# Second MLP matmul phase: SBUF pool placement, split accumulator and its load points, a deferred weight combination, and the DMA queue of the last activation stores

A Trainium2 kernel in Tile, reviewed for correctness before it was run.

## The reference

~~~python
import jax, jax.numpy as jnp
from jax import lax
import numpy as np
D_MODEL = 1024
BATCH = 1
SEQ = 1024
DEPTH = 1
GRID_W = 64
D_MIX = 2 * D_MODEL
SSM_HEADS = 16
SSM_HEAD_DIM = 64
D_SSM = SSM_HEADS * SSM_HEAD_DIM
SSM_GROUPS = 2
HEADS_PER_GROUP = SSM_HEADS // SSM_GROUPS
D_STATE = 128
D_CONV = 5
CHUNK = 128
CONV_DIM = D_SSM + 2 * SSM_GROUPS * D_STATE
NA_HEADS = 16
NA_HEAD_DIM = 64
D_NA = NA_HEADS * NA_HEAD_DIM
NA_MAX_ROWS = 8
NA_COLS = 16
D_FF = 4 * D_MODEL
PROJ_DIM = D_SSM + CONV_DIM + 2 * SSM_HEADS + 3 * D_NA
EPS = 1e-5
kernel_name = "hymba_ssd_natten_sqrelu_block"
def rmsnorm(x, w):
    xf = x.astype(jnp.float32)
    y = xf * lax.rsqrt(jnp.mean(xf * xf, axis=-1, keepdims=True) + EPS)
    return (y * w.astype(jnp.float32)).astype(x.dtype)
def depthwise_conv_centred(u, w, b):
    pad_l = (D_CONV - 1) // 2
    out = lax.conv_general_dilated(
        u, w.astype(u.dtype)[:, None, :], window_strides=(1,),
        padding=[(pad_l, D_CONV - 1 - pad_l)],
        dimension_numbers=("NWC", "WIO", "NWC"),
        feature_group_count=u.shape[-1])
    return out + b.astype(u.dtype)
def ssd_chunked(xdt, log_a, b_mat, c_mat):
    bsz, t = xdt.shape[:2]
    nc = t // CHUNK
    xc = xdt.astype(jnp.float32).reshape(bsz, nc, CHUNK, SSM_GROUPS, HEADS_PER_GROUP, SSM_HEAD_DIM)
    ac = log_a.astype(jnp.float32).reshape(bsz, nc, CHUNK, SSM_GROUPS, HEADS_PER_GROUP)
    bc = b_mat.astype(jnp.float32).reshape(bsz, nc, CHUNK, SSM_GROUPS, D_STATE)
    cc = c_mat.astype(jnp.float32).reshape(bsz, nc, CHUNK, SSM_GROUPS, D_STATE)
    a_cum = jnp.cumsum(ac, axis=2)
    seg = a_cum[:, :, :, None] - a_cum[:, :, None, :]
    lower = jnp.tril(jnp.ones((CHUNK, CHUNK), dtype=bool))[None, None, :, :, None, None]
    decay = jnp.exp(jnp.where(lower, seg, -jnp.inf))
    cb = jnp.einsum("bclgn,bcsgn->bclsg", cc, bc)
    y_diag = jnp.einsum("bclsge,bcsgep->bclgep", cb[..., None] * decay, xc)
    decay_to_end = jnp.exp(a_cum[:, :, -1:] - a_cum)
    chunk_states = jnp.einsum("bclgn,bclgep->bcgepn", bc, xc * decay_to_end[..., None])
    chunk_decay = jnp.exp(a_cum[:, :, -1])
    def step(h, inp):
        s_c, d_c = inp
        return d_c[..., None, None] * h + s_c, h
    h0 = jnp.zeros((bsz, SSM_GROUPS, HEADS_PER_GROUP, SSM_HEAD_DIM, D_STATE), jnp.float32)
    _, h_in = lax.scan(step, h0, (jnp.moveaxis(chunk_states, 1, 0), jnp.moveaxis(chunk_decay, 1, 0)))
    h_in = jnp.moveaxis(h_in, 0, 1)
    y_off = jnp.einsum("bclgn,bcgepn->bclgep", cc, h_in) * jnp.exp(a_cum)[..., None]
    return (y_diag + y_off).reshape(bsz, t, SSM_GROUPS, HEADS_PER_GROUP, SSM_HEAD_DIM)
def ssd_mixer(z, xbc, dt_raw, conv_w, conv_b, dt_bias_f, dt_bias_b, a_log_f, a_log_b, d_skip, norm_w):
    bsz, t, _ = xbc.shape
    xbc = jax.nn.silu(depthwise_conv_centred(xbc, conv_w, conv_b))
    xs, b_mat, c_mat = jnp.split(xbc, [D_SSM, D_SSM + SSM_GROUPS * D_STATE], axis=-1)
    xs = xs.astype(jnp.float32).reshape(bsz, t, SSM_GROUPS, HEADS_PER_GROUP, SSM_HEAD_DIM)
    b_mat = b_mat.reshape(bsz, t, SSM_GROUPS, D_STATE)
    c_mat = c_mat.reshape(bsz, t, SSM_GROUPS, D_STATE)
    dt_f_raw, dt_b_raw = jnp.split(dt_raw.astype(jnp.float32), 2, axis=-1)
    dt_f = jax.nn.softplus(dt_f_raw + dt_bias_f.astype(jnp.float32)).reshape(bsz, t, SSM_GROUPS, HEADS_PER_GROUP)
    dt_b = jax.nn.softplus(dt_b_raw + dt_bias_b.astype(jnp.float32)).reshape(bsz, t, SSM_GROUPS, HEADS_PER_GROUP)
    a_f = -jnp.exp(a_log_f.astype(jnp.float32)).reshape(SSM_GROUPS, HEADS_PER_GROUP)
    a_b = -jnp.exp(a_log_b.astype(jnp.float32)).reshape(SSM_GROUPS, HEADS_PER_GROUP)
    flip = lambda u: jnp.flip(u, axis=1)
    y_f = ssd_chunked(xs * dt_f[..., None], dt_f * a_f, b_mat, c_mat)
    y_b = flip(ssd_chunked(flip(xs * dt_b[..., None]), flip(dt_b * a_b), flip(b_mat), flip(c_mat)))
    y = y_f + y_b + d_skip.astype(jnp.float32).reshape(SSM_GROUPS, HEADS_PER_GROUP)[..., None] * xs
    gw = D_SSM // SSM_GROUPS
    g = y.reshape(bsz, t, SSM_GROUPS, gw) * jax.nn.silu(z.astype(jnp.float32)).reshape(bsz, t, SSM_GROUPS, gw)
    g = g * lax.rsqrt(jnp.mean(g * g, axis=-1, keepdims=True) + EPS)
    g = g * norm_w.astype(jnp.float32).reshape(SSM_GROUPS, gw)
    return g.reshape(bsz, t, D_SSM).astype(z.dtype)
def neighbourhood_attention(q, k, v, q_norm_w, k_norm_w, rpb):
    bsz, t, _ = q.shape
    rows = t // GRID_W
    kh = min(NA_MAX_ROWS, rows)
    q = rmsnorm(q.reshape(bsz, t, NA_HEADS, NA_HEAD_DIM), q_norm_w) * (NA_HEAD_DIM ** -0.5)
    k = rmsnorm(k.reshape(bsz, t, NA_HEADS, NA_HEAD_DIM), k_norm_w)
    qg = q.reshape(bsz, rows, GRID_W, NA_HEADS, NA_HEAD_DIM)
    kg = k.reshape(bsz, rows, GRID_W, NA_HEADS, NA_HEAD_DIM)
    vg = v.reshape(bsz, rows, GRID_W, NA_HEADS, NA_HEAD_DIM)
    col = jnp.arange(GRID_W)
    c0 = jnp.clip(col - NA_COLS // 2, 0, GRID_W - NA_COLS)
    col_win = c0[:, None] + jnp.arange(NA_COLS)
    col_rel = col_win - col[:, None] + (NA_COLS - 1)
    def row_block(i):
        r0 = jnp.clip(i - kh // 2, 0, rows - kh)
        q_i = lax.dynamic_index_in_dim(qg, i, axis=1, keepdims=False)
        k_rows = lax.dynamic_slice_in_dim(kg, r0, kh, axis=1)
        v_rows = lax.dynamic_slice_in_dim(vg, r0, kh, axis=1)
        k_win = k_rows[:, :, col_win]
        v_win = v_rows[:, :, col_win]
        row_rel = r0 + jnp.arange(kh) - i + (NA_MAX_ROWS - 1)
        bias = rpb[:, row_rel[None, :, None], col_rel[:, None, :]]
        s = jnp.einsum("bjhd,bajchd->bhjac", q_i, k_win).astype(jnp.float32) + bias.astype(jnp.float32)[None]
        p = jax.nn.softmax(s.reshape(bsz, NA_HEADS, GRID_W, kh * NA_COLS), axis=-1)
        p = p.reshape(bsz, NA_HEADS, GRID_W, kh, NA_COLS).astype(v.dtype)
        return jnp.einsum("bhjac,bajchd->bjhd", p, v_win)
    out = lax.map(row_block, jnp.arange(rows))
    return jnp.moveaxis(out, 0, 1).reshape(bsz, t, D_NA)
def hybrid_layer(x, norm_mix_w, w_in, conv_w, conv_b, dt_bias_fwd, dt_bias_bwd, a_log_fwd, a_log_bwd,
                 d_skip, ssm_norm_w, q_norm_w, k_norm_w, rel_pos_bias, w_out, norm_mlp_w, w_mlp_in, w_mlp_out):
    h = rmsnorm(x, norm_mix_w)
    proj = h @ w_in
    offs = np.cumsum([D_SSM, CONV_DIM, 2 * SSM_HEADS, D_NA, D_NA]).tolist()
    z, xbc, dt_raw, q, k, v = jnp.split(proj, offs, axis=-1)
    y_ssm = ssd_mixer(z, xbc, dt_raw, conv_w, conv_b, dt_bias_fwd, dt_bias_bwd,
                      a_log_fwd, a_log_bwd, d_skip, ssm_norm_w)
    y_na = neighbourhood_attention(q, k, v, q_norm_w, k_norm_w, rel_pos_bias)
    x = x + jnp.concatenate([y_ssm, y_na.astype(y_ssm.dtype)], axis=-1) @ w_out
    h = rmsnorm(x, norm_mlp_w)
    return x + jnp.square(jax.nn.relu(h @ w_mlp_in)) @ w_mlp_out
def setup_inputs(seed: int = 0) -> dict:
    key = jax.random.key(seed)
    ks = jax.random.split(key, 20)
    f32 = jnp.float32
    L = DEPTH
    nrm = lambda k, shape, s: jax.random.normal(k, shape, f32) * s
    dt0 = jnp.exp(jax.random.uniform(ks[4], (L, 2, SSM_HEADS), f32, np.log(1e-3), np.log(1e-1)))
    dt_bias = dt0 + jnp.log(-jnp.expm1(-dt0))
    a_log = jnp.log(jax.random.uniform(ks[5], (L, 2, SSM_HEADS), f32, 1.0, 16.0))
    return {
        "x": jax.random.normal(ks[0], (BATCH, SEQ, D_MODEL), f32),
        "norm_mix_w": 1.0 + nrm(ks[1], (L, D_MODEL), 0.02),
        "w_in": nrm(ks[2], (L, D_MODEL, PROJ_DIM), D_MODEL ** -0.5),
        "conv_w": nrm(ks[3], (L, D_CONV, CONV_DIM), D_CONV ** -0.5),
        "conv_b": nrm(ks[6], (L, CONV_DIM), 0.02),
        "dt_bias_fwd": dt_bias[:, 0],
        "dt_bias_bwd": dt_bias[:, 1],
        "a_log_fwd": a_log[:, 0],
        "a_log_bwd": a_log[:, 1],
        "d_skip": 1.0 + nrm(ks[7], (L, SSM_HEADS), 0.02),
        "ssm_norm_w": 1.0 + nrm(ks[8], (L, D_SSM), 0.02),
        "q_norm_w": 1.0 + nrm(ks[9], (L, NA_HEAD_DIM), 0.02),
        "k_norm_w": 1.0 + nrm(ks[10], (L, NA_HEAD_DIM), 0.02),
        "rel_pos_bias": nrm(ks[11], (L, NA_HEADS, 2 * NA_MAX_ROWS - 1, 2 * NA_COLS - 1), 0.1),
        "w_out": nrm(ks[12], (L, D_MIX, D_MODEL), D_MIX ** -0.5),
        "norm_mlp_w": 1.0 + nrm(ks[13], (L, D_MODEL), 0.02),
        "w_mlp_in": nrm(ks[14], (L, D_MODEL, D_FF), D_MODEL ** -0.5),
        "w_mlp_out": nrm(ks[15], (L, D_FF, D_MODEL), D_FF ** -0.5),
    }
def reference(x, norm_mix_w, w_in, conv_w, conv_b, dt_bias_fwd, dt_bias_bwd, a_log_fwd, a_log_bwd,
              d_skip, ssm_norm_w, q_norm_w, k_norm_w, rel_pos_bias, w_out, norm_mlp_w, w_mlp_in, w_mlp_out):
    for layer in range(DEPTH):
        x = hybrid_layer(x, norm_mix_w[layer], w_in[layer], conv_w[layer], conv_b[layer],
                         dt_bias_fwd[layer], dt_bias_bwd[layer], a_log_fwd[layer], a_log_bwd[layer],
                         d_skip[layer], ssm_norm_w[layer], q_norm_w[layer], k_norm_w[layer],
                         rel_pos_bias[layer], w_out[layer], norm_mlp_w[layer],
                         w_mlp_in[layer], w_mlp_out[layer])
    return x
_drawn_inputs = setup_inputs
def setup_inputs(seed=0):
    import zlib
    import numpy as np
    out = dict(_drawn_inputs(seed))
    spreads = {}
    factors = {'norm_mix_w': 2.885,
     'conv_b': 2.881,
     'd_skip': 8.0,
     'ssm_norm_w': 5.012,
     'q_norm_w': 8.0,
     'k_norm_w': 8.0,
     'rel_pos_bias': 6.867,
     'norm_mlp_w': 3.349}
    for name, (base, spread) in spreads.items():
        noise = np.random.default_rng([zlib.crc32(name.encode()), seed]).standard_normal(out[name].shape)
        drawn = base * np.exp(spread * noise) if base else spread * noise
        out[name] = __import__('jax').numpy.asarray(drawn.astype(out[name].dtype))
    for name, factor in factors.items():
        out[name] = (out[name] * factor).astype(out[name].dtype)
    return out
~~~

## The kernel before

This version passed the check below.

Parts that the change does not touch are left out, as marked.

~~~python
from contextlib import ExitStack
import numpy as np
import concourse.bass as bass
import concourse.tile as tile
from concourse import mybir
from concourse._compat import with_exitstack
F32 = mybir.dt.float32
F32R = mybir.dt.float32r
BF16 = mybir.dt.bfloat16
I32 = mybir.dt.int32
AF = mybir.ActivationFunctionType
ALU = mybir.AluOpType
PSUM = bass.MemoryType.PSUM
DRAM = bass.MemoryType.DRAM
P = 128
T = 1024
D = 1024
NT = T // P
KD = D // P
PROJ = 5664
OFF_Z, OFF_X, OFF_DT, OFF_Q, OFF_K, OFF_V = 0, 1024, 2560, 2592, 3616, 4640
DFF = 4096
EPS = 1e-5
NEG = -1.0e30
HD = 64
# ... lines 26 to 72 left out
):
    nc = tc.nc
    mul, add, sub = ALU.mult, ALU.add, ALU.subtract
    cp = ctx.enter_context(tc.tile_pool(name="cp", bufs=1))
    wp = ctx.enter_context(tc.tile_pool(name="wp", bufs=1))
    ps = ctx.enter_context(tc.tile_pool(name="ps", bufs=1, space=PSUM))
    dr = ctx.enter_context(tc.tile_pool(name="dr", bufs=1, space=DRAM))
    phase = {}
    def enter_phase(ph, i, mm, extra):
        phase["ps"] = ph.enter_context(
            tc.tile_pool(name=f"ps{i}", bufs=1, space=PSUM, reuse_waits="tile")
# ... lines 84 to 89 left out
        if extra:
            wx = ph.enter_context(tc.tile_pool(name=f"wx{i}", bufs=1, reuse_waits="tile"))
            phase["w"] += [wx] * extra
            phase["r"] += [wx]
    def ps_mm(name="mm"):
        return phase["ps"].tile([P, 512], F32, tag="mm", name=name, bufs=phase["mm"])
    def ps_tp(name="tp"):
        return ps.tile([P, 512], F32, tag="tp", name=name, bufs=2)
    def ps_s(name="s"):
        return ps.tile([P, 512], F32, tag="s", name=name, bufs=2)
    def ps_v(name="v"):
        return phase["ps"].tile([P, 512], F32, tag="v", name=name, bufs=phase["v"])
    q_dr = dr.tile([8, 4, HD, T], F32, name="q_dr")
    k_dr = dr.tile([2, 2, 4, P, T], F32, name="k_dr")
    v_dr = dr.tile([NT, P, 16, 2, HD], F32, name="v_dr")
    sz_dr = dr.tile([NT, P, D], F32, name="sz_dr")
    xs_dr = dr.tile([NT, P, D], F32, name="xs_dr")
    y1_dr = dr.tile([NT, P, D], F32, name="y1_dr")
    y_dr = dr.tile([NT, P, D], F32, name="y_dr")
    na_dr = dr.tile([NT, P, D], F32, name="na_dr")
    cum_dr = dr.tile([2, P, P], F32, name="cum_dr")
    t2_dr = dr.tile([16, 16, 8, 384], F32, name="t2_dr")
    t1_dr = dr.tile([16, 8, 31, 24], F32, name="t1_dr")
    ident = cp.tile([P, P], F32, name="ident")
    half = cp.tile([P, 8], F32, name="half")
    nc.gpsimd.memset(half, -0.5)
    def load_w(view, lo_eng, n=1024):
# ... lines 117 to 120 left out
        raw = rpool.tile(
            [P, 1024], F32, tag="wraw", name="wraw", bufs=phase["r"].count(rpool)
        )
        hi = pool.tile([P, 1024], F32R, tag="wh", name="wh", bufs=nb)
        lo = pool.tile([P, 1024], F32R, tag="wl", name="wl", bufs=nb)
# ... lines 126 to 155 left out
    def split_from_psum(hi, lo, src, scalar=None):
        if scalar is None:
            nc.scalar.activation(hi, src, AF.Copy)
            nc.vector.tensor_tensor(lo, src, hi.bitcast(F32), op=sub)
        else:
            nc.scalar.activation(hi, src, AF.Copy, scale=scalar)
            nc.vector.scalar_tensor_tensor(
# ... lines 163 to 169 left out
    def inv_rms(pool, ss, n, width, tag):
        r = pool.tile([P, width], F32, tag=tag, name=tag, bufs=2)
        nc.gpsimd.tensor_scalar(r, ss, 1.0 / n, EPS, op0=mul, op1=add)
        nc.gpsimd.tensor_tensor(r, r, half[:, 0:width], op=ALU.pow)
        return r
    def transpose_split(th, tl, t, hn):
        for g in range(2):
            pt = (ps_tp if g else ps_s)("ptn")
            for j in range(4):
                k = 4 * g + j
# ... lines 180 to 182 left out
            dst = (slice(None), slice(4 * g, 4 * g + 4), slice(t * P, (t + 1) * P))
            split_from_psum(th[dst], tl[dst], pt.rearrange("p (j t) -> p j t", j=4))
    with ExitStack() as ph:
        enter_phase(ph, 1, 3, 1)
        hp = ph.enter_context(tc.tile_pool(name="hp", bufs=1))
        hTh = hp.tile([P, KD, T], F32R, name="hTh")
        hTl = hp.tile([P, KD, T], F32R, name="hTl")
        sp = ph.enter_context(tc.tile_pool(name="sp", bufs=1, side="right"))
        bT = sp.tile([P, 2, T], F32, name="bT")
        cT = sp.tile([P, 2, T], F32, name="cT")
        bNh = sp.tile([P, NT, 2, P], F32R, name="bNh")
        bNl = sp.tile([P, NT, 2, P], F32R, name="bNl")
        acum = sp.tile([P, 2, NT, 16], F32, name="acum")
        c1 = sp.tile([P, 2, NT, 16], F32, name="c1")
        e1 = sp.tile([P, 2, NT, 16], F32, name="e1")
        ed = sp.tile([P, 2, NT, 16], F32, name="ed")
        wd = sp.tile([P, 2, NT, 16], F32, name="wd")
        dt = sp.tile([P, 2, NT, 16], F32, name="dt")
        rcol = cp.tile([P, NT], F32, name="rcol")
        with ExitStack() as p0:
            xp = p0.enter_context(tc.tile_pool(name="xp", bufs=2, side="right", reuse_waits="tile"))
            wb = xp.tile([P, D], F32, name="wb", bufs=1)
            ssq = xp.tile([P, NT], F32, name="ssq", bufs=1)
# ... lines 206 to 212 left out
            for t in range(NT):
                xt = xp.tile([P, D], F32, tag="xt", name="xt", bufs=6)
                xts.append(xt)
                hn = xp.tile([P, D], F32, tag="hn", name="hn", bufs=2)
                eng = nc.gpsimd if t in (2, 5) else nc.vector
                for h in range(2):
                    s = slice(h * 512, (h + 1) * 512)
# ... lines 220 to 242 left out
        prow = sp.tile([82, P], F32, name="prow", bufs=1)
# ... lines 244 to 251 left out
        pcol = cp.tile([P, 82], F32, name="pcol")
# ... lines 253 to 256 left out
        cst = sp.tile([P, 3, P], F32, name="cst")
        nc.sync.dma_start(cst, cst_d[:, P:].rearrange("p (a f) -> p a f", a=3))
        tri_f, tri_b, ones = (cst[:, i] for i in range(3))
        lmask = sp.tile([P, P], I32, name="lmask")
        nc.sync.dma_start(lmask, lmask_d)
        dsk = sp.tile([P, 16], F32, name="dsk")
# ... lines 263 to 268 left out
        with ExitStack() as p1:
            qp = p1.enter_context(tc.tile_pool(name="qp", bufs=2, side="right", reuse_waits="tile"))
            rrow = qp.tile([P, T], F32, name="rrow", bufs=1)
            for h in range(2):
                dg = qp.tile([P, 4, P], F32, tag="dg", name="dg", bufs=1)
# ... lines 274 to 282 left out
            def decays():
                wraw = qp.tile([P, KD, 32], F32, tag="smxr", name="wraw", bufs=1)
# ... lines 285 to 287 left out
                wdt = qp.tile([P, KD, 2, 32], F32R, tag="xn", name="wdt")
# ... lines 289 to 292 left out
                dtT = qp.tile([P, T], F32, tag="acc", name="dtT")
# ... lines 294 to 316 left out
                bias = qp.tile([P, 2, 16], F32, name="bias", bufs=1)
                nega = qp.tile([P, 2, 16], F32, name="nega", bufs=1)
# ... lines 319 to 323 left out
                def tmp(name):
                    return qp.tile(sm, F32, tag="sm" + name, name=name, bufs=1)
# ... lines 326 to 339 left out
                nc.vector.tensor_scalar(nega, nega, -1.0, None, op0=mul)
                tt = tmp("tt")
                nc.vector.tensor_scalar(tt, u, 2.0, None, op0=add)
                nc.vector.reciprocal(tt, tt)
                nc.vector.tensor_tensor(tt, tt, u, op=mul)
                t2 = tmp("t2")
                nc.vector.tensor_tensor(t2, tt, tt, op=mul)
                pl = tmp("pl")
                nc.vector.tensor_scalar(pl, t2, 1.0 / 17, None, op0=mul)
                for n in (15, 13, 11, 9, 7, 5, 3):
                    nc.vector.scalar_tensor_tensor(pl, pl, 1.0 / n, t2, op0=add, op1=mul)
                nc.vector.scalar_tensor_tensor(pl, pl, 1.0, tt, op0=add, op1=mul)
                nc.vector.tensor_scalar(xr, xr, 0.0, None, op0=ALU.max)
                nc.vector.scalar_tensor_tensor(dt, pl, 2.0, xr, op0=mul, op1=add)
# ... lines 354 to 372 left out
                cum = qp.tile([P, 256], F32, name="cum", bufs=1)
# ... lines 374 to 376 left out
            def xbc(fts):
                todo = []
                for ft in fts:
                    eng = nc.gpsimd if ft > 7 else nc.vector
                    get = early.get(ft) or load_w_col(w_in[0], OFF_X + ft * P, P, eng)
                    ub = qp.tile([P, T + 4], F32, tag="ub", name="ub")
# ... lines 383 to 397 left out
            def conv(ft, ub):
                def tap(k):
                    return pcol[:, k * 12 + ft : k * 12 + ft + 1]
                acc = qp.tile([P, T], F32, tag="acc", name="acc")
                nc.scalar.activation(
                    acc,
                    ub[:, 0:T],
                    AF.Identity,
# ... lines 406 to 408 left out
                for k in range(1, 5):
                    nc.vector.scalar_tensor_tensor(
                        acc, ub[:, k : k + T], tap(k), acc, op0=mul, op1=add
                    )
                dst = acc if ft < 8 else (bT, cT)[(ft - 8) // 2][:, ft % 2, :]
                nc.scalar.activation(dst, acc, AF.Silu)
                if ft >= 10:
                    return
                xn = qp.tile([P, NT, P], F32, tag="xn", name="xn") if ft < 8 else None
                for g in range(2):
# ... lines 419 to 427 left out
                    if ft < 8:
                        nc.scalar.copy(xn[:, 4 * g : 4 * g + 4, :], pv)
                    else:
                        s = (slice(None), slice(4 * g, 4 * g + 4), ft - 8)
                        split_from_psum(bNh[s], bNl[s], pv)
# ... lines 433 to 445 left out
            for g in range(2):
                get = load_w_nat(w_in[0], 0, KD, OFF_Z + 512 * g, nc.vector)
                for t in range(NT):
# ... lines 449 to 452 left out
                    zs = qp.tile([P, 512], F32, tag="zs", name="zs")
# ... lines 454 to 459 left out
        with ExitStack() as p2:
            qp = p2.enter_context(tc.tile_pool(name="qs", bufs=2, side="right", reuse_waits="tile"))
            zt = qp.tile([P, 192], F32, tag="y1", name="zt")
# ... lines 463 to 475 left out
            def decay_state(d, c, g, xw):
                prev = st[d][g]
                pS = ps_s("pS")
                xh = qp.tile([P, 512], F32R, tag="xh", name="xh", bufs=1)
                xl = qp.tile([P, 512], F32R, tag="xl", name="xl", bufs=1)
                nc.scalar.activation(xh, xw, AF.Copy)
                nc.vector.tensor_tensor(xl, xw, xh.bitcast(F32), op=sub)
                mm3(pS, bNh[:, c, g, :], bNl[:, c, g, :], xh, xl, True, True)
                new = prev and prev[0]
                if prev is None:
                    new = qp.tile([P, 512], F32, tag=f"st{d}{g}", name="st", bufs=1)
                    nc.vector.tensor_copy(new, pS)
                else:
                    dec = ed[:, d, c, 8 * g : 8 * g + 8]
                    nc.gpsimd.tensor_tensor(h8(new), h8(new), hb(dec), op=mul)
                    nc.vector.tensor_tensor(new, new, pS, op=add)
                sh = qp.tile([P, 512], F32R, tag=f"sh{g}", name="sh", bufs=1)
                sl = qp.tile([P, 512], F32R, tag=f"sl{g}", name="sl", bufs=1)
# ... lines 494 to 496 left out
            def carried(d, c, g):
                py = ps_s("py")
                ct = cT[:, g, c * P : (c + 1) * P]
                ch = qp.tile([P, P], F32R, tag="ch", name="ch", bufs=2)
                cl = qp.tile([P, P], F32R, tag="cl", name="cl", bufs=2)
# ... lines 502 to 504 left out
                yo = qp.tile([P, 512], F32, tag="yo", name="yo", bufs=1)
# ... lines 506 to 508 left out
            def gated(y1, c, g):
                gs = slice(g * 512, (g + 1) * 512)
                sz = qp.tile([P, 512], F32, tag="sz", name="sz")
                nc.sync.dma_start(sz, sz_dr[c, :, gs])
                nc.vector.tensor_tensor(y1, y1, sz, op=mul)
                ss = qp.tile([P, 1], F32, tag="ss", name="ss")
# ... lines 515 to 518 left out
            def backward(c, g):
                hs = slice(8 * g, 8 * g + 8)
                cs = slice(c * P, (c + 1) * P)
                xs = qp.tile([P, 512], F32, tag="xs", name="xs")
# ... lines 523 to 529 left out
                cd = qp.tile([P, 1], F32, tag="cd", name="cd")
# ... lines 531 to 533 left out
                cf = qp.tile([P, 8], F32, tag="cf", name="cf")
# ... lines 535 to 538 left out
                for q in range(2):
                    h0 = 8 * g + 4 * q
                    rb = qp.tile([P, 2, 4, P], F32, tag="rb", name="rb", bufs=2)
                    r0 = c * 16 + h0
                    nc.sync.dma_start(
                        rb.rearrange("p d h s -> p d (h s)"),
                        cum_dr[:, r0 : r0 + 4, :]
                        .rearrange("d h s -> d (h s)")
                        .partition_broadcast(P),
                    )
                    for d in range(2):
                        nc.gpsimd.tensor_tensor(
                            rb[:, d],
                            rb[:, d],
                            c1[:, d, c, h0 : h0 + 4].unsqueeze(2).broadcast_to([P, 4, P]),
                            op=sub,
                        )
                    nc.vector.copy_predicated(
                        rb[:, 0],
                        lmask.unsqueeze(1).broadcast_to([P, 4, P]),
                        rb[:, 1],
                    )
                    nc.scalar.activation(rb[:, 0], rb[:, 0], AF.Exp)
                    gm = rb[:, 0]
                    nc.vector.tensor_tensor(
                        gm, rb[:, 0], cb.unsqueeze(1).broadcast_to([P, 4, P]), op=mul
                    )
                    for j in range(4):
# ... lines 567 to 574 left out
                y1 = qp.tile([P, 512], F32, tag="y1", name="y1")
# ... lines 576 to 582 left out
                else:
                    if c > 0:
                        yf = qp.tile([P, 512], F32, tag="yo", name="yf", bufs=1)
# ... lines 586 to 588 left out
                if c > 0:
                    xw = qp.tile([P, 512], F32, tag="xw", name="xw", bufs=1)
                    nc.gpsimd.tensor_tensor(h8(xw), h8(xs), hb(wd[:, 1, c, hs]), op=mul)
                    decay_state(1, c, g, xw)
            def forward(c, g):
# ... lines 594 to 599 left out
                if c >= NT // 2:
                    y1 = qp.tile([P, 512], F32, tag="y1", name="y1")
# ... lines 602 to 604 left out
                if c < NT - 1:
                    xs = qp.tile([P, 512], F32, tag="xs", name="xs")
                    nc.sync.dma_start(xs, xs_dr[c, :, gs])
                    xw = qp.tile([P, 512], F32, tag="xw", name="xw", bufs=1)
# ... lines 609 to 622 left out
            def normed_split(pt, rt, w):
                qn = hp.tile([P, 512], F32, tag="qn", name="qn", bufs=2)
                nc.scalar.activation(qn, pt, AF.Square, scale=rt)
                ss = hp.tile([P, 8], F32, tag="sq", name="sq", bufs=2)
# ... lines 627 to 635 left out
                hl = hp.tile([P, 2, 512], F32R, tag="hl", name="hl", bufs=2)
                split_from_psum(hl[:, 0], hl[:, 1], tp, w)
                return hl.bitcast(F32).rearrange("f a (p t) -> f a p t", p=4)
            for g in range(2):
# ... lines 640 to 657 left out
                for b, pt, rt in qkv_proj(OFF_V, g):
                    hl = hp.tile([P, 8, 2, HD], F32R, tag="hl", name="hl", bufs=2)
                    split_from_psum(hl[:, :, 0], hl[:, :, 1], h8(pt), rt)
                    nc.scalar.dma_start(v_dr[b, :, 8 * g : 8 * g + 8], hl.bitcast(F32))
    ORD = (1, 2, 6, 5, 7, 3, 4)
# ... lines 663 to 666 left out
    def ring_tile(key, pools, tags, dts):
# ... lines 668 to 670 left out
        return [
            pool.tile([P, 1024], d, tag=t, name=t, bufs=pools.count(pool))
# ... lines 673 to 677 left out
    x2_dr = dr.tile([NT, P, D], F32, name="x2_dr")
    act_dr = [dr.tile([7, P, 4, 512], F32, name=f"act_dr{i}") for i in range(4)]
    x2s = ExitStack()
    x2p = x2s.enter_context(tc.tile_pool(name="x2p", bufs=1, reuse_waits="tile"))
    x2 = x2p.tile([P, NT, D], F32, name="x2")
    b0s = ExitStack()
    with ExitStack() as ph:
        enter_phase(ph, 2, 2, 0)
        b0 = b0s.enter_context(
            tc.tile_pool(name="b0", bufs=2, side="right", reuse_waits="tile")
        )
        pa = ExitStack()
        yp, cb, yt, b1, ap = (
            pa.enter_context(
                tc.tile_pool(name=n, bufs=2, side="right", reuse_waits="tile")
# ... lines 693 to 695 left out
        nam = cb.tile([P, 7 * P], F32, name="nam", bufs=1)
# ... lines 697 to 700 left out
        def w_out_part(part, yt):
            for f in range(4 * part + len(yt), 4 * part + 4):
                yl = yp.tile([P, T], F32R, tag="yl", name="yl", bufs=4)
                yh = yp.tile([P, T], F32R, tag="yh", name="yh", bufs=4)
                yf = yl.bitcast(F32)
                if f < 8:
# ... lines 707 to 719 left out
                    for h in range(2):
# ... lines 721 to 723 left out
                        )
                else:
                    nc.sync.dma_start(yf, na_dr[f - 8])
                    split_na(yh, yl, yf, nc.gpsimd)
# ... lines 728 to 745 left out
        def fill(n=1):
            while filler and n:
                try:
                    next(filler[0])
# ... lines 750 to 752 left out
        def load_qkv(p):
            bp = (b0, b1)[p % 2]
            q = bp.tile([P, 2, T], F32R, tag="q", name="q", bufs=1)
            nc.sync.dma_start(q.bitcast(F32), q_dr[p].rearrange("(h a) d t -> (a d) h t", h=2))
            k = bp.tile([P, 2, T], F32R, tag="k", name="k", bufs=1)
# ... lines 758 to 761 left out
            kl = bp.tile([P, 2 - p % 2, T], F32R, tag="kl", name="kl", bufs=1)[:, 0]
            nc.sync.dma_start(kl.bitcast(F32), k_dr[p // 4, 1, p % 4])
            v = bp.tile([P, NT, 2, P], F32R, tag="v", name="v", bufs=1)
# ... lines 765 to 770 left out
        def bias_for(h):
            if h % 2 == 0:
                raw = cb.tile([P, 2, 384], F32, tag="braw", name="braw", bufs=1)
# ... lines 774 to 777 left out
            mb = cb.tile([P, 7 * P], F32, tag="mb", name="mb")
# ... lines 779 to 788 left out
        pth = ap.tile([P, NT, 3, P], F32R, name="pth", bufs=1)
        ptl = ap.tile([P, NT, 3, P], F32R, name="ptl", bufs=1)
        def attend(hh, mb, q, k, kl, v, yT):
            hp = slice(HD * hh, HD * hh + HD)
            nmx = ap.tile([P, 8], F32, tag="nmx", name="nmx")
            den = ap.tile([P, 8], F32, tag="den", name="den")
            pv = [ps_v("pv0"), None]
            def weigh(g):
                b0, b1 = max(g - 1, 0), min(g + 2, NT)
                for i in range(2):
# ... lines 799 to 801 left out
                    first, last = g == 3 * i, g == 4 + 3 * i
                    if first and i:
                        pv[1] = ps_v("pv1")
                    for pt in (pth, ptl):
                        pvm = nc.tensor.matmul(
                            pv[i][:, (c0 - 4 * i) * P : (c1 - 4 * i) * P],
                            lhsT=v[:, g, hh],
                            rhs=pt[:, g, c0 - g + 1 : c1 - g + 1, :],
                            start=first and pt is pth,
                            stop=last and pt is ptl,
                            skip_group_check=True,
                        )
# ... lines 814 to 820 left out
            for b in range(NT):
                g0, g1 = max(b - 1, 0), min(b + 2, NT)
                m = g1 - g0
                n = m * P
                o = (3 if b == 0 else 5 if b == NT - 1 else 0) * P
                qs, ks = slice(b * P, (b + 1) * P), slice(g0 * P, g1 * P)
                pt = ps_s("psc")
# ... lines 828 to 833 left out
                pr = ap.tile([P, 384], F32, tag="pr", name="pr", bufs=5)
# ... lines 835 to 878 left out
        for p in range(8):
            q, k, kl, v = load_qkv(p)
            if p == 7:
                for j, tag in enumerate(("q", "k", "v")):
                    hl = b0.tile([P, 2, T], F32R, tag=tag, name="hl", bufs=1)
# ... lines 884 to 887 left out
            yT = yt.tile([P, T], F32, tag="yT", name="yT", bufs=1)
# ... lines 889 to 892 left out
            else:
                hl = b0.tile([P, 2, T], F32R, tag="kl", name="hl", bufs=1)
# ... lines 895 to 902 left out
        wq, hA = (
            b0s.enter_context(tc.tile_pool(name=n, bufs=1, side="right", reuse_waits="tile"))
# ... lines 905 to 907 left out
        def hc_tile(i, n):
            if i in (5, 6):
                tag = {(6, 0): "q", (6, 1): "k", (5, 0): "v", (5, 1): "kl"}[i, n]
                return b0.tile([P, 4, 512], F32R, tag=tag, name=f"h{i}", bufs=1)
            return hA.tile([P, 4, 512], F32R, tag=f"h{i}{n}", name=f"h{i}")
        def side_pair(i, n):
            t = hA.tile([P, 2, 1024], F32R, tag=f"h{i}{n}", name="wside")
# ... lines 915 to 917 left out
        np_ = ph.enter_context(tc.tile_pool(name="np", bufs=2, reuse_waits="tile"))
        wb = np_.tile([P, D], F32, name="wb2", bufs=1)
        nc.sync.dma_start(wb, norm_mlp_w.partition_broadcast(P)[:, 0, :])
        h1 = []
        for k2 in range(2):
            raw = wp.tile([P, 1024], F32, tag="wraw", name="wraw", bufs=2)
# ... lines 924 to 932 left out
            return h1[k // 2][0][:, s], h1[k // 2][1][:, s]
        def turned(src, i, t, tag):
            pt = tag("ptn")
            for j in range(4):
                nc.tensor.transpose(pt[:, j * P : (j + 1) * P], src[:, j * P : (j + 1) * P], ident)
            s = (slice(None), slice(None), slice(t * P, t * P + P))
            split_from_psum(hc[i][0][s], hc[i][1][s], pt.rearrange("p (j t) -> p j t", j=4))
        def factors(t):
            if t < 4:
                turned(x2[:, t, 0:512], 1, t, ps_tp)
                turned(x2[:, t, 512:1024], 2, t, ps_s)
                return
            u, v = x2[:, t - 4, :], x2[:, t, :]
            turned(v[:, 512:1024], 3, t - 4, ps_tp)
            for o, p, q in (
                (u[:, 0:512], v[:, 0:512], u[:, 0:512]),
                (v[:, 0:512], v[:, 512:1024], v[:, 0:512]),
                (v[:, 512:1024], v[:, 512:1024], u[:, 0:512]),
                (u[:, 512:1024], u[:, 512:1024], v[:, 512:1024]),
            ):
                nc.vector.tensor_tensor(o, p, q, op=sub)
        before = None
        for t in (0, 4, 1, 5, 2, 6, 3, 7):
            xt = x2[:, t, :]
            for h, get in enumerate((get0, get1)):
                pt = ps_mm("po")
                s = slice(t * P, (t + 1) * P)
                for k in range(4):
                    yh, yl = last[k]
                    mm3(pt, yh[:, s], yl[:, s], *get(k), k == 0, k == 3)
                d = xt[:, h * 512 : (h + 1) * 512]
                nc.vector.tensor_tensor(d, d, pt, op=add)
            nc.sync.dma_start(x2_dr[t], xt)
            jk = np_.tile([P, D], BF16, tag="jk", name="jk", bufs=1)
            ss = np_.tile([P, 1], F32, tag="ss", name="ss")
            nc.scalar.activation(jk, xt, AF.Square, accum_out=ss)
            r = inv_rms(np_, ss, D, 1, "r0")
            nc.vector.scalar_tensor_tensor(xt, xt, r, wb, op0=mul, op1=mul)
            if before is not None:
                factors(before)
            before = t
    raws, hls = [wp] * 2 + [wq] * 6, [wp] * 3
    def raw_tile():
        return ring_tile("raw", raws, ("wraw",), (F32,))[0]
    def w_split(src, eng):
        hl = ring_tile("hl", hls, ("wh", "wl"), (F32R, F32R))
        split_to(hl, src, eng)
        return hl
    with ExitStack() as ph:
        phase["ps"] = ph.enter_context(
            tc.tile_pool(name="ps3", bufs=1, space=PSUM, reuse_waits="tile")
        )
        phase["mm"] = 4
        hq = None
        def t_factor(i):
            hc[i] = [hc_tile(i, n) for n in range(2)]
            for t in range(4):
                u, v = x2[:, t, :], x2[:, t + 4, :]
                src = {6: v[:, 512:1024], 5: u[:, 0:512], 7: v[:, 0:512], 4: u[:, 512:1024]}[i]
                turned(src, i, t, ps_s)
        class Block:
            def __init__(self, fb):
                self.fb = fb
                self.a = {}
                self.load("11")
                self.X = [ps_mm("px1") for _ in range(2)]
                self.w = {}
            def load(self, *names):
                for n in names:
                    if n in self.a:
                        continue
                    kh, fh = int(n[1]) - 1, int(n[0]) - 1
                    self.a[n] = raw_tile()
                    c0 = self.fb * 512 + fh * 256
                    nc.sync.dma_start(
                        self.a[n].rearrange("p (k f) -> p k f", k=4),
                        w_mlp_in[0][kh * 512 : (kh + 1) * 512, c0 : c0 + 256].rearrange(
                            "(k p) f -> p k f", p=P
                        ),
                    )
            def split(self, i, hl=None):
                a = self.a
                if i != 1:
                    self.load("12", "21", "22")
                if i == 6:
                    a["s1"], a["s2"] = raw_tile(), raw_tile()
                    nc.vector.tensor_tensor(a["s1"], a["21"], a["22"], op=add)
                    nc.vector.tensor_tensor(a["s2"], a["s1"], a["11"], op=sub)
                    nc.vector.tensor_tensor(a["21"], a["11"], a["21"], op=sub)
                elif i == 3:
                    nc.vector.tensor_tensor(a["12"], a["12"], a["s2"], op=sub)
                src = a[{1: "11", 2: "12", 3: "12", 4: "22", 5: "s1", 6: "s2", 7: "21"}[i]]
                if hl is None:
                    self.w[i] = w_split(src, nc.gpsimd)
                else:
                    split_to(hl, src, nc.gpsimd)
                    self.w[i] = hl
            def product(self, i):
                if i == 2:
                    self.Y = [ps_tp("py1") for _ in range(2)]
                elif i == 5:
                    self.Y = [ps_s("pz1") for _ in range(2)]
                self.to = self.X if i in (1, 6, 7, 4) else self.Y
                wh, wl = self.w[i]
                hh, hl = hc[i]
                for j in range(2):
                    for k in range(4):
                        s = slice(k * 256 + j * P, k * 256 + j * P + P)
                        chain(
                            self.to[j], wh[:, s], wl[:, s], hh[:, k], hl[:, k],
                            i in (1, 2, 5) and k == 0, k == 3,
                        )
            def tiles(self):
                cA, cB, sA, sB = (
                    hq.tile([P, 2, 2, 512], F32, tag="q", name="cq", bufs=4) for _ in range(4)
                )
                self.c = {1: cA[:, 0], 2: cA[:, 1], 3: cB[:, 0], 4: cB[:, 1]}
                self.s = sA[:, 0], sA[:, 1], sB[:, 0]
            def store(self, i, src):
                nc.sync.dma_start(
                    act_dr[self.fb // 2][i - 1, :, 2 * (self.fb % 2) : 2 * (self.fb % 2) + 2, :],
                    src,
                )
            def sums(self, i):
                c11, c12, c21, c22 = (self.c[n] for n in (1, 2, 3, 4))
                for j, pt in enumerate(self.to):
                    if i in (1, 6, 5):
                        nc.scalar.copy({1: c11, 6: c12, 5: c22}[i][:, j], pt)
                    elif i == 4:
                        nc.scalar.activation(c21[:, j], pt, AF.Relu)
                    else:
                        c = {2: c11, 7: c22, 3: c12}[i][:, j]
                        nc.vector.tensor_tensor(c, c, pt, op=add)
                c = {2: c11, 7: c22, 3: c12, 4: c21}.get(i)
                if c is None:
                    return
                if i != 4:
                    nc.scalar.activation(c, c, AF.Relu)
                nc.scalar.activation(c, c, AF.Square)
                s1, s2, s4 = self.s
                if i == 2:
                    self.store(1, c11)
                elif i == 7:
                    self.store(4, c22)
                elif i == 3:
                    nc.vector.tensor_tensor(s1, c12, c22, op=add)
                    self.store(5, s1)
                    nc.vector.tensor_tensor(s2, s1, c11, op=sub)
                    self.store(6, s2)
                    nc.vector.tensor_tensor(c12, c11, c12, op=sub)
                    self.store(7, c12)
                elif i == 4:
                    self.store(2, c21)
                    nc.vector.tensor_tensor(s4, c21, s2, op=sub)
                    self.store(3, s4)
        k0 = Block(0)
        k0.split(1)
        k0.split(2, side_pair(4, 0))
        factors(3)
        k0.product(1)
        factors(7)
        k0.load("12", "21", "22")
        t_factor(6)
        k0.product(2)
        k1 = Block(1)
        k1.split(1, side_pair(4, 1))
        t_factor(5)
        t_factor(7)
        k1.product(1)
        t_factor(4)
        x2s.close()
        hq = ph.enter_context(tc.tile_pool(name="hq", bufs=1, reuse_waits="tile"))
        for fb in range(8):
            kb = (k0, k1)[fb] if fb < 2 else Block(fb)
            kb.load("12", "21", "22")
            kb.tiles()
            for i in ORD:
                if i not in kb.w:
                    kb.split(i)
                if not (i == 1 and fb < 2 or i == 2 and fb == 0):
                    kb.product(i)
                elif i == 1:
                    kb.to = kb.X
                else:
                    kb.to = kb.Y
                kb.sums(i)
    b0s.close()
    with ExitStack() as ph:
        phase["ps"] = ph.enter_context(
            tc.tile_pool(name="ps4", bufs=1, space=PSUM, reuse_waits="tile")
        )
        xa, wy, ar_, a1, a3, a2, ra = (
            ph.enter_context(tc.tile_pool(name=n, bufs=1, side="right", reuse_waits="tile"))
            for n in ("xa", "wy", "ar", "a1", "a3", "a2", "ra")
        )
        rb = ph.enter_context(tc.tile_pool(name="rb", bufs=1, reuse_waits="tile"))
        acc = xa.tile([P, NT, D], F32, name="acc")
        hls[:] = [wy] * 3 + [wp] * 3
        ring["hl"] = ring["raw"] = 0
        raw_a = [wp] * 2 + [ra] * 4
        raw_b = [rb] * 8
        ahl = [a1] * 2 + [a2] * 2 + [a3] * 2
        ring["rb"] = ring["ahl"] = 0
        def raw_of(n):
            if n in ("11", "21"):
                return ring_tile("raw", raw_a, ("wraw",), (F32,))[0]
            return ring_tile("rb", raw_b, ("wraw",), (F32,))[0]
        def a_split(fb, i, u):
            ar = ar_.tile([P, 1024], F32, tag="ar", name="ar", bufs=4)
            nc.sync.dma_start(
                ar.rearrange("p (a t) -> p a t", a=2), act_dr[fb][i - 1, :, 2 * u : 2 * u + 2, :]
            )
            pool = ahl[ring["ahl"] % 6]
            ring["ahl"] += 1
            t = pool.tile([P, 2, 1024], F32R, tag="ahl", name="ahl", bufs=2)
            split_to((t[:, 0], t[:, 1]), ar, nc.vector)
            return t[:, 0], t[:, 1]
        for fb in range(4):
            bq = []
            for u in range(2):
                bq.append({n: raw_of(n) for n in ("11", "21", "12", "22")})
            for n in ("11", "21", "12", "22"):
                for u in range(2):
                    r0 = (2 * fb + u) * 512 + (int(n[0]) - 1) * 256
                    d0 = (int(n[1]) - 1) * 512
                    nc.sync.dma_start(
                        bq[u][n].rearrange("p (a d) -> p a d", a=2),
                        w_mlp_out[0][r0 : r0 + 256, d0 : d0 + 512].rearrange(
                            "(a p) d -> p a d", p=P
                        ),
                    )
            X = [ps_mm("px2") for _ in range(4)]
            Y = [ps_tp("py2"), ps_tp("py2"), ps_s("py2"), ps_s("py2")]
            if fb == 0:
                for t in range(NT):
                    nc.sync.dma_start(acc[:, t, :], x2_dr[t])
            for i in ORD:
                wa = []
                for u in range(2):
                    q = bq[u]
                    if i == 6:
                        q["t1"], q["t2"] = raw_of("t1"), raw_of("t2")
                        nc.vector.tensor_tensor(q["t1"], q["12"], q["11"], op=sub)
                        nc.vector.tensor_tensor(q["t2"], q["22"], q["t1"], op=sub)
                        nc.vector.tensor_tensor(q["12"], q["22"], q["12"], op=sub)
                    elif i == 4:
                        nc.vector.tensor_tensor(q["21"], q["21"], q["t2"], op=sub)
                    src = q[{1: "11", 2: "21", 3: "22", 4: "21", 5: "t1", 6: "t2", 7: "12"}[i]]
                    wa.append((a_split(fb, i, u), w_split(src, nc.gpsimd)))
                if i == 5:
                    Y = [ps_tp("pz2"), ps_tp("pz2"), ps_s("pz2"), ps_s("pz2")]
                for t in range(4):
                    pt = (X if i in (1, 6, 7, 4) else Y)[t]
                    ts = slice(t * P, t * P + P)
                    for u in range(2):
                        (ah, al), (wh, wl) = wa[u]
                        for a in range(2):
                            s = slice(a * 512 + t * P, a * 512 + t * P + P)
                            d = slice(a * 512, a * 512 + 512)
                            chain(
                                pt, ah[:, s], al[:, s], wh[:, d], wl[:, d],
                                i in (1, 2, 5) and u + a == 0, u + a == 2,
                            )
                    th, dh = {1: (0, 0), 2: (0, 0), 6: (0, 1), 3: (0, 1), 5: (1, 1), 7: (1, 1), 4: (1, 0)}[i]
                    tt = 4 * th + t
                    d = acc[:, tt, dh * 512 : (dh + 1) * 512]
                    nc.vector.tensor_tensor(d, d, pt, op=add)
                    if fb == 3 and i in (2, 7, 3, 4):
                        nc.sync.dma_start(
                            out[0, tt * P : (tt + 1) * P, dh * 512 : (dh + 1) * 512], d
                        )
_INS = [
    "x",
    "norm_mix_w",
    "w_in",
    "conv_w",
    "conv_b",
    "dt_bias_fwd",
    "dt_bias_bwd",
    "a_log_fwd",
    "a_log_bwd",
    "d_skip",
    "ssm_norm_w",
    "q_norm_w",
    "k_norm_w",
    "rel_pos_bias",
    "w_out",
    "norm_mlp_w",
    "w_mlp_in",
    "w_mlp_out",
]
def kernel(**inputs):
    import concourse.bacc as bacc
    from concourse.bass_utils import run_bass_kernel_spmd
    nc = bacc.Bacc("TRN2", target_bir_lowering=False, num_devices=1)
    arrays, args = {}, []
    given = [(f"in_{n}_dram", np.ascontiguousarray(inputs[n])) for n in _INS]
    shaped = zip(("cst_dram", "lmask_dram", "namask_dram"), shape_constants())
    for name, a in given + list(shaped):
        arrays[name] = a
        args.append(
            nc.dram_tensor(name, a.shape, mybir.dt.from_np(a.dtype), kind="ExternalInput").ap()
        )
    args.append(nc.dram_tensor("out_0_dram", (1, T, D), F32, kind="ExternalOutput").ap())
    with tile.TileContext(nc, schedule_with_timeline_sim=True) as tc:
        hymba_block(tc, *args)
    r = run_bass_kernel_spmd(nc, [arrays], core_ids=[0])
    return r.results[0]["out_0_dram"]
~~~

## The change

The change shortens the hand-over from the first MLP matmul to the second. The last block's activation stores go out on the scalar DMA queue, so the second phase's loads on the sync queue do not stand behind them. The phase's pools are laid out again so that what is needed first can take memory that the previous phase frees first, and the residual accumulator becomes two half tiles loaded just before each is needed. One Winograd weight difference moves from product 6 to product 7, where it is first used.

~~~diff
--- before.py
+++ after.py
@@ -1048,9 +1048,9 @@
                 )
                 self.c = {1: cA[:, 0], 2: cA[:, 1], 3: cB[:, 0], 4: cB[:, 1]}
                 self.s = sA[:, 0], sA[:, 1], sB[:, 0]
             def store(self, i, src):
-                nc.sync.dma_start(
+                (nc.scalar if self.fb == 7 else nc.sync).dma_start(
                     act_dr[self.fb // 2][i - 1, :, 2 * (self.fb % 2) : 2 * (self.fb % 2) + 2, :],
                     src,
                 )
             def sums(self, i):
@@ -1120,14 +1120,16 @@
     with ExitStack() as ph:
         phase["ps"] = ph.enter_context(
             tc.tile_pool(name="ps4", bufs=1, space=PSUM, reuse_waits="tile")
         )
-        xa, wy, ar_, a1, a3, a2, ra = (
+        rb, wy, ar_, a1, a2, ra, x0 = (
             ph.enter_context(tc.tile_pool(name=n, bufs=1, side="right", reuse_waits="tile"))
-            for n in ("xa", "wy", "ar", "a1", "a3", "a2", "ra")
+            for n in ("rb", "wy", "ar", "a1", "a2", "ra", "x0")
         )
-        rb = ph.enter_context(tc.tile_pool(name="rb", bufs=1, reuse_waits="tile"))
-        acc = xa.tile([P, NT, D], F32, name="acc")
+        x1, a3 = (
+            ph.enter_context(tc.tile_pool(name=n, bufs=1, reuse_waits="tile")) for n in ("x1", "a3")
+        )
+        acc = [p.tile([P, NT // 2, D], F32, name="acc") for p in (x0, x1)]
         hls[:] = [wy] * 3 + [wp] * 3
         ring["hl"] = ring["raw"] = 0
         raw_a = [wp] * 2 + [ra] * 4
         raw_b = [rb] * 8
@@ -1162,24 +1164,26 @@
                         ),
                     )
             X = [ps_mm("px2") for _ in range(4)]
             Y = [ps_tp("py2"), ps_tp("py2"), ps_s("py2"), ps_s("py2")]
-            if fb == 0:
-                for t in range(NT):
-                    nc.sync.dma_start(acc[:, t, :], x2_dr[t])
             for i in ORD:
                 wa = []
                 for u in range(2):
                     q = bq[u]
                     if i == 6:
                         q["t1"], q["t2"] = raw_of("t1"), raw_of("t2")
                         nc.vector.tensor_tensor(q["t1"], q["12"], q["11"], op=sub)
                         nc.vector.tensor_tensor(q["t2"], q["22"], q["t1"], op=sub)
+                    elif i == 7:
                         nc.vector.tensor_tensor(q["12"], q["22"], q["12"], op=sub)
                     elif i == 4:
                         nc.vector.tensor_tensor(q["21"], q["21"], q["t2"], op=sub)
                     src = q[{1: "11", 2: "21", 3: "22", 4: "21", 5: "t1", 6: "t2", 7: "12"}[i]]
                     wa.append((a_split(fb, i, u), w_split(src, nc.gpsimd)))
+                if fb == 0 and i in (1, 6):
+                    h = i == 6
+                    for t in range(4):
+                        nc.sync.dma_start(acc[h][:, t, :], x2_dr[4 * h + t])
                 if i == 5:
                     Y = [ps_tp("pz2"), ps_tp("pz2"), ps_s("pz2"), ps_s("pz2")]
                 for t in range(4):
                     pt = (X if i in (1, 6, 7, 4) else Y)[t]
@@ -1194,9 +1198,9 @@
                                 i in (1, 2, 5) and u + a == 0, u + a == 2,
                             )
                     th, dh = {1: (0, 0), 2: (0, 0), 6: (0, 1), 3: (0, 1), 5: (1, 1), 7: (1, 1), 4: (1, 0)}[i]
                     tt = 4 * th + t
-                    d = acc[:, tt, dh * 512 : (dh + 1) * 512]
+                    d = acc[th][:, t, dh * 512 : (dh + 1) * 512]
                     nc.vector.tensor_tensor(d, d, pt, op=add)
                     if fb == 3 and i in (2, 7, 3, 4):
                         nc.sync.dma_start(
                             out[0, tt * P : (tt + 1) * P, dh * 512 : (dh + 1) * 512], d
~~~

## The check

The check is the build for the chip, then a run in the instruction-level simulator with its race detector on. The run must end, and the outputs must be finite and agree with the reference within bounds. The ways it can end:

A. it passes
B. a data race: two accesses to the same memory (SBUF, PSUM or DRAM) that nothing orders, a PSUM bank conflict among them
C. a semaphore race: a wait that different increments can meet, or an increment or clear that is not ordered with a wait and can change what the wait sees
D. deadlock or hang: instructions wait on each other for ever, whether the build finds the cycle, the simulator stops, or the run times out
E. NaN or inf turns up in an output or on the way
F. wrong values: finite, but they differ from the reference by more than the check allows
G. a read of memory that was never written or still holds another tile's data, or an access out of bounds
H. the build refuses the kernel: no space, an operand or instruction that the hardware rules do not allow, or a check of the builder such as low-precision accumulation
I. the chip stops the program with an error

## The review, before the run

**Deferred weight difference (values).** `ORD` is `(1, 2, 6, 5, 7, 3, 4)`.
- At `i == 6` the code computes `t1 = 12 - 11` and `t2 = 22 - t1` from the original `12`.
- At `i == 5` the source is `t1`. Nothing reads `12` between products 6 and 7.
- At `i == 7` the new branch overwrites `q["12"]` with `22 - 12`, just before `src` picks it for the same `u`.
- Product 3 reads `22`, which is never overwritten. Product 4 uses `21 - t2`, with `t2` still alive.

The operands are the same, so the numerics are unchanged.

**Split accumulator (indices, unwritten reads).** `th` per product is 1:0, 2:0, 6:0, 5:1, 7:1, 3:0, 4:1.
- `acc[0]` is loaded at `fb == 0, i == 1`, before the adds of product 1.
- `acc[1]` is loaded at `i == 6`. Its first add is in product 5, the next in `ORD`.
- `h` is a bool, so `acc[h]` selects 0 or 1 and `4 * h + t` gives rows 0..3 and 4..7.
- The adds use `acc[th][:, t, ...]`, and the output rows still use `tt = 4 * th + t`.

All eight row tiles are covered. `x2_dr` was written in phase 2, and the dependency is tracked through the DRAM tile.

**Space.**
- Right side before: 32 (`xa`) + 24 (`wy`) + 16 (`ar`) + 48 (`a1`, `a2`, `a3`) + 16 (`ra`) = 136 KiB, with 32 KiB of `rb` on the left.
- Right side after: 32 (`rb`) + 24 + 16 + 32 + 16 + 16 (`x0`) = 136 KiB, with 16 (`x1`) + 16 (`a3`) on the left.

Both sides keep their totals, so the layout that built before still fits. Each side is still opened and closed as a stack.

**Slots.**
- `rb` has 8 slots. Each `fb` writes `12`, `22`, `t1` and `t2` for two `u`, which is 8 tiles, all dead by the end of that `fb`.
- The last use of `12` was already the split at `i == 7`, so its life is no longer.
- `raw_a` gets 4 tiles per `fb` from a ring of 6.
- `ahl` and `hls` each advance 2 per product over rings of 6.
- Each `acc` pool holds one tile.

The order of `ring_tile` and `raw_of` calls is unchanged. In code order no tile waits for a slot that a later instruction must free, so no cycle appears.

**Reuse of phase 3 memory.**
- `x1` and `a3` land where `hq` kept the four 8 KiB `cq` tiles.
- Among the last readers of that memory are now the `nc.scalar` stores of block 7.
- The sync load of `acc[1]` and the splits into `a3` must wait for those DMAs to complete.
- `reuse_waits="tile"` made `rb`, which held the same 32 KiB, wait in the same way in the passing version. Among the readers, only the queue of the stores differs.
- `rb`, `x0` and the other right-hand pools cover what `b0`, `wq` and `hA` held. Their readers are matmuls and splits that precede phase 4 in code order.

**Stores on the scalar queue.**
- `act_dr[3]` is written by block 6 on sync (columns 0:2) and by block 7 on scalar (2:4). The slices are disjoint.
- The reads are in `a_split` at `fb == 3`, ordered by tracked dependencies rather than by queue.
- The scalar sequencer may stand waiting for vector results such as `s1` or `s4`. Those depend only on earlier work, so this costs time and makes no cycle.
- Scalar DMAs already run beside sync DMAs in phase 1 (`v_dr`), so mixing the two queues' completion semaphores is not new.
- `c12` is overwritten before its own store 7. Stores 1, 4, 5 and 6 read `c11`, `c22`, `s1` and `s2`, which are not rewritten within the block.

**PSUM.** `px2` uses 4 banks, `tp` 2 and `s` 2, which is 8. The `chain` start and stop conditions are untouched.

**Names and dtypes.** Seven pools unpack into seven names, and `a3` is defined before `ahl`. The two `acc` tiles live in different pools, and F32 is kept throughout.

**Least trusted place.** The `hq` → `x1`/`a3` hand-over deserves the least trust, because a DMA on one queue now releases memory that a DMA on another queue fills. Tile generates that wait, and the code asks for nothing unusual.

Chances: A 90%, B 3%, C 1%, D 3%, E 0.5%, F 1%, G 0.5%, H 1%, I 0%.

Forecast: A.

## The result

The version passed the check.

## An earlier try

An earlier version of this change read memory that it had not written, or went out of bounds:

~~~text
RuntimeError: Attempt to read data for sbuf tensor acc_11397 (id: 1316) accessed memory that's potentially conflicting with
  - h1_8796 (line 912, id: 1083)
~~~

From that version to this one:

~~~diff
--- before.py
+++ after.py
@@ -1160,34 +1160,35 @@
                     nc.sync.dma_start(
                         bq[u][n].rearrange("p (a d) -> p a d", a=2),
                         w_mlp_out[0][r0 : r0 + 256, d0 : d0 + 512].rearrange(
                             "(a p) d -> p a d", p=P
                         ),
                     )
             X = [ps_mm("px2") for _ in range(4)]
             Y = [ps_tp("py2"), ps_tp("py2"), ps_s("py2"), ps_s("py2")]
             for i in ORD:
-                if fb == 0 and i in (6, 5):
-                    for t in range(4):
-                        nc.sync.dma_start(acc[i == 5][:, t, :], x2_dr[4 * (i == 5) + t])
                 wa = []
                 for u in range(2):
                     q = bq[u]
                     if i == 6:
                         q["t1"], q["t2"] = raw_of("t1"), raw_of("t2")
                         nc.vector.tensor_tensor(q["t1"], q["12"], q["11"], op=sub)
                         nc.vector.tensor_tensor(q["t2"], q["22"], q["t1"], op=sub)
                     elif i == 7:
                         nc.vector.tensor_tensor(q["12"], q["22"], q["12"], op=sub)
                     elif i == 4:
                         nc.vector.tensor_tensor(q["21"], q["21"], q["t2"], op=sub)
                     src = q[{1: "11", 2: "21", 3: "22", 4: "21", 5: "t1", 6: "t2", 7: "12"}[i]]
                     wa.append((a_split(fb, i, u), w_split(src, nc.gpsimd)))
+                if fb == 0 and i in (1, 6):
+                    h = i == 6
+                    for t in range(4):
+                        nc.sync.dma_start(acc[h][:, t, :], x2_dr[4 * h + t])
                 if i == 5:
                     Y = [ps_tp("pz2"), ps_tp("pz2"), ps_s("pz2"), ps_s("pz2")]
                 for t in range(4):
                     pt = (X if i in (1, 6, 7, 4) else Y)[t]
                     ts = slice(t * P, t * P + P)
                     for u in range(2):
                         (ah, al), (wh, wl) = wa[u]
                         for a in range(2):
                             s = slice(a * 512 + t * P, a * 512 + t * P + P)
~~~

## Which parts matter

Each of these was run through the same check:

- the change without its part at lines 1052 to 1052 (from `nc.sync.dma_start(`) of the kernel before: passed the check
- the change without its part at lines 1124 to 1129 (from `xa, wy, ar_, a1, a3, a2, ra = (`) of the kernel before: was refused by the build ("IndexError: too many indices for AP: access pattern is 2-dimensional, but 3 were indexed /   line 1240, in kernel: hymba_block(tc, *args) /   line 1183, in hymba_block: nc.sync.dma_start(acc[h][:, t, :], x2_dr[4 * h + t])")

## Why

**Load points of the split accumulator.** This is the place the evidence decides. The update is `nc.vector.tensor_tensor(d, d, pt, op=add)`, so `d` must hold the residual before the first add.

With `ORD = (1, 2, 6, 5, 7, 3, 4)` and the `th` table, the order of halves is 0, 0, 0, 1, 1, 0, 1. `acc[0]` is therefore needed from product 1 and `acc[1]` from product 5. The passing version writes under `if fb == 0 and i in (1, 6)`: `acc[0]` in the trip of product 1, ahead of that trip's `t` loop, and `acc[1]` one product before it is needed. With the DMA first in code order, Tile sees a write followed by a read and makes the add wait.

The earlier try had `if fb == 0 and i in (6, 5)`. `acc[1]` was still loaded in time, at product 5. `acc[0]` was loaded only at product 6, after four adds of product 1 and four of product 2 had named it.

A tile takes its slot at its first write, and there the first write was the add itself. Its read therefore found bytes of an earlier owner. The tool named that owner as `h1_8796`, a name that `hc_tile` builds with `name=f"h{i}"` in pool `hA`. `hA` was a right-side pool, as is `x0`, which holds `acc[0]`.

No wait was missing: the code asked for the read before the load. Had the read been let through, the later load would have overwritten the sums of products 1 and 2 in that half (not run). The shown difference between the two versions is this move alone, and it separates a refusal from a pass.

**The old owners of the new pools.** On the right, `x0` lies over memory of phase 3's pools, as the message of the earlier try confirms for `hA`. On the left, `x1` and `a3` take 16 KiB each, the 32 KiB that `rb` took before, and as much as the four `cq` tiles of `hq` held on that side in phase 3. These three pools carry `reuse_waits="tile"`, and the first write into each of their tiles is a DMA or a split that can wait for the old tile's last reader.

**Stores on the scalar queue.** `(nc.scalar if self.fb == 7 else nc.sync)` changes who issues the last block's stores. The reads in `a_split` at `fb == 3` depend on the `act_dr[3]` tile, not on a shared queue. The run with this line left as before also passed, so the pass depends on neither queue.

**Deferred difference.** `q["12"]` becomes `22 - 12` at `i == 7`, before `src` is taken in the same `u` trip. Products 6 and 5 read `t2` and `t1`, built from the old `12`. Placing the subtraction after `src` and its split would have given product 7 the plain `12` (not run).

**Space.** The right side stays at 136 KiB and the left at 32 KiB for these pools, and the build accepted it.

**Not settled.** The run without the pool part was refused with "too many indices for AP", because `acc` was then one tile and `acc[h]` had already used up a dimension. That shows only that the tile list and its indexing belong together. It does not test the new pool order against the old. The deferred subtraction was not run alone, and no time was shown for any version.

## On a chip

The pass does not show that the scalar queue gains time. The Trainium skill's "DMA: Bandwidth & Descriptors" says that DMAs from different issuing engines share the same 16 DMA engines, and that only a completion semaphore orders a DMA behind another whose bytes it reads. Whether the generated waits hold under real timing between the scalar stores and the sync loads was not shown on a chip.

## The review in hindsight

The forecast was right. The deciding step was: "`acc[0]` is loaded at `fb == 0, i == 1`, before the adds of product 1", together with the list of `th` per product. The earlier try failed at exactly that point, with the load two places too late in `ORD`: at product 6 instead of product 1.

The ranking is open to question, though no run showed the hand-over to be less risky. The review gave least trust to the "`hq` → `x1`/`a3` hand-over" and the queue of its readers. The run with the store line left as before passed as well, and the earlier try failed at the load point of `acc[0]`, on the right side. That spot depends on hand-written order, since Tile cannot supply a load that stands after its use. The hand-over is ordered by generated waits.

The slot counts, the pool sums and the argument about `12` agree with the pass, though no run isolated them.

## What to carry to other kernels

When a load is moved later towards its first use, list the loop's real order of uses for each piece and check that the load stands ahead of the first one in code, an in-place add counting as a read. Tile orders accesses to the same bytes as the code states them: in the earlier try the load stood after the add, and the read met an older tile's bytes. When one tile becomes several, change its declaration and every index together, as the refused build shows.
